# A change to a kernel

A Trainium2 kernel in Tile. Each change is traced through the code before it is run; then its result is given, and at the end why.

## The inputs

From the reference program:

~~~python
D_MODEL = 1024
BATCH = 1
SEQ = 1024
DEPTH = 1
DN_HEADS = 8
DN_HEAD_DIM = 128
DN_W = DN_HEADS * DN_HEAD_DIM
DN_CONV = 4
DN_CHUNK = 64
NSA_HEADS = 16
NSA_GROUPS = 4
NSA_REP = NSA_HEADS // NSA_GROUPS
NSA_HEAD_DIM = 64
NSA_W = NSA_HEADS * NSA_HEAD_DIM
NSA_KV_W = NSA_GROUPS * NSA_HEAD_DIM
CMP_LEN = 32
CMP_STRIDE = 16
CMP_HIDDEN = 2 * NSA_HEAD_DIM
SLC_LEN = 64
SLC_TOPK = 8
WINDOW = 256
ATT_QBLK = 128
SLC_QBLK = 64
D_FF = 4 * D_MODEL
IN_WIDTH = 4 * DN_W + 2 * DN_HEADS + NSA_W + 6 * NSA_KV_W + 3 * NSA_HEADS + 2 * D_MODEL
EPS = 1e-6
NEG = -1e30
FORCE = 1e9
kernel_name = "hybrid_gdn_nsa_parallel_block"
_drawn_inputs = setup_inputs
def setup_inputs(seed: int = 0) -> dict:
    key = jax.random.key(seed)
    ks = jax.random.split(key, 24)
    f32 = jnp.float32
    L = DEPTH
    def nrm(k, shape, scale):
        return jax.random.normal(k, shape, f32) * scale
    def gain(k, n):
        return 1.0 + 0.02 * jax.random.normal(k, (L, n), f32)
    dt = jnp.exp(jax.random.uniform(ks[4], (L, DN_HEADS), f32, math.log(1e-3), math.log(1e-1)))
    flat = CMP_LEN * NSA_HEAD_DIM
    return {
        "x": nrm(ks[0], (BATCH, SEQ, D_MODEL), 1.0),
        "norm_mix": gain(ks[1], D_MODEL),
        "w_in": nrm(ks[2], (L, D_MODEL, IN_WIDTH), D_MODEL ** -0.5),
        "dn_conv": nrm(ks[3], (L, DN_CONV, 3 * DN_W), DN_CONV ** -0.5),
        "dn_a_log": jnp.log(jax.random.uniform(ks[5], (L, DN_HEADS), f32, 1.0, 16.0)),
        "dn_dt_bias": dt + jnp.log(-jnp.expm1(-dt)),
        "dn_out_norm": gain(ks[6], DN_HEAD_DIM),
        "nsa_q_norm": gain(ks[7], NSA_HEAD_DIM),
        "nsa_k_norm_cmp": gain(ks[8], NSA_HEAD_DIM),
        "nsa_k_norm_slc": gain(ks[9], NSA_HEAD_DIM),
        "nsa_k_norm_win": gain(ks[10], NSA_HEAD_DIM),
        "cmp_pos_k": nrm(ks[11], (L, CMP_LEN, NSA_HEAD_DIM), 0.1),
        "cmp_w1_k": nrm(ks[12], (L, flat, CMP_HIDDEN), flat ** -0.5),
        "cmp_w2_k": nrm(ks[13], (L, CMP_HIDDEN, NSA_HEAD_DIM), CMP_HIDDEN ** -0.5),
        "cmp_pos_v": nrm(ks[14], (L, CMP_LEN, NSA_HEAD_DIM), 0.1),
        "cmp_w1_v": nrm(ks[15], (L, flat, CMP_HIDDEN), flat ** -0.5),
        "cmp_w2_v": nrm(ks[16], (L, CMP_HIDDEN, NSA_HEAD_DIM), CMP_HIDDEN ** -0.5),
        "w_proj_dn": nrm(ks[17], (L, DN_W, D_MODEL), DN_W ** -0.5),
        "w_proj_nsa": nrm(ks[18], (L, NSA_W, D_MODEL), NSA_W ** -0.5),
        "w_out": nrm(ks[19], (L, D_MODEL, D_MODEL), D_MODEL ** -0.5),
        "norm_mlp": gain(ks[20], D_MODEL),
        "w_up": nrm(ks[21], (L, D_MODEL, D_FF), D_MODEL ** -0.5),
        "w_down": nrm(ks[22], (L, D_FF, D_MODEL), D_FF ** -0.5),
    }
def setup_inputs(seed=0):
    import zlib
    import numpy as np
    out = dict(_drawn_inputs(seed))
    spreads = {}
    factors = {'norm_mix': 4.202,
     'dn_out_norm': 8.0,
     'nsa_q_norm': 8.0,
     'nsa_k_norm_cmp': 107.304,
     'nsa_k_norm_slc': 24.492,
     'nsa_k_norm_win': 25.612,
     'cmp_pos_k': 8.0,
     'cmp_pos_v': 26.704,
     'norm_mlp': 12.792}
    for name, (base, spread) in spreads.items():
        noise = np.random.default_rng([zlib.crc32(name.encode()), seed]).standard_normal(out[name].shape)
        drawn = base * np.exp(spread * noise) if base else spread * noise
        out[name] = __import__('jax').numpy.asarray(drawn.astype(out[name].dtype))
    for name, factor in factors.items():
        out[name] = (out[name] * factor).astype(out[name].dtype)
    return out
~~~

## The kernel

This version passes the check below. Parts that the changes do not touch are left out, as marked.

~~~python
from contextlib import ExitStack
from types import SimpleNamespace
import numpy as np
import concourse.bass as bass
import concourse.tile as tile
from concourse import mybir
from concourse._compat import with_exitstack
F32 = mybir.dt.float32
F32R = mybir.dt.float32r
BF16 = mybir.dt.bfloat16
AF = mybir.ActivationFunctionType
OP = mybir.AluOpType
AX = mybir.AxisListType
PSUM = bass.MemoryType.PSUM
DRAM = bass.MemoryType.DRAM
S = 1024
D = 1024
NT = 8
# ... lines 19 to 32 left out
def constants():
# ... lines 34 to 61 left out
    bt = pos // 64
    forced = (j == 0) | (j == bt)
    okm = ((j <= bt) & ~forced).astype(f).reshape(128, 128)
    addm = np.where(forced, 1e9, np.where(j <= bt, 0.0, -1e30)).astype(f).reshape(128, 128)
    def far(pos):
        v = np.stack([-f(slope(h)) * (pos - 512).astype(f) for h in range(16)]).reshape(4, 4, -1)
        out = []
        for _ in range(3):
            hi = (v.view(np.uint32) & np.uint32(0xFFFFF000)).view(f)
            out.append(hi)
# ... lines 72 to 87 left out
    for i, names in enumerate(CONST):
# ... lines 89 to 92 left out
        packs.append(np.ascontiguousarray(np.concatenate([parts[k] for k in names], axis=1)))
    return packs, at, kx, kcc
def prep(I):
    f = np.float32
    I = {k: np.asarray(v, dtype=f) for k, v in I.items()}
# ... lines 98 to 110 left out
    cst, _, kx, kcc = constants()
# ... lines 112 to 115 left out
    for n in ("k", "v"):
        cw1.append(I["cmp_w1_" + n][0].reshape(4, 4, 128, 128).transpose(0, 2, 1, 3))
        cpos.append(I["cmp_pos_" + n][0].reshape(16, 128).T)
    cw1, cpos = np.stack(cw1), np.stack(cpos)
    cw2 = np.stack([I[n][0] for n in ("cmp_w2_k", "cmp_w2_v")])
    wd = I["w_down"][0].reshape(32, 128, 2, 512).transpose(0, 2, 1, 3)
    return dict(
        x=con(I["x"][0].T.reshape(8, 128, 1024)), w_dn=units(dn, 32), w_gt=units(gt, 16), w_sm=units(sm, 1)[0], w_cp=units(w[:, 5136:5648], 4), w_nb=con(nb),
        w_pd=units(I["w_proj_dn"][0], 8), w_pn=units(pn, 8), w_o=units(I["w_out"][0], 8), w_u=units(I["w_up"][0], 32),
        w_d=con(wd), cols=con(cols), rows=con(rows), cw1=con(cw1), cpos=con(cpos), cw2=con(cw2),
        cst0=cst[0], cst1=cst[1], cst2=cst[2], kx=kx, kcc=kcc)
@with_exitstack
def body(ctx: ExitStack, tc: tile.TileContext, A, out):
    nc = tc.nc
    V, SC, GP, PE, SY = nc.vector, nc.scalar, nc.gpsimd, nc.tensor, nc.sync
    _, AT, _, _ = constants()
    PL, stacks = SimpleNamespace(), {}
    def pool(n, bufs=1, side="left", **kw):
        stacks[n] = ExitStack()
        setattr(PL, n, stacks[n].enter_context(tc.tile_pool(name=n, bufs=bufs, side=side, **kw)))
    def bank(n, bufs):
        pool(n, bufs, space=PSUM)
    def shut(*names):
        for n in names:
            stacks.pop(n).close()
    cp = ctx.enter_context(tc.tile_pool(name="consts", bufs=1))
    wp = ctx.enter_context(tc.tile_pool(name="wp", bufs=1))
    pool("cq")
    dr = ctx.enter_context(tc.tile_pool(name="scratch", bufs=1, space=DRAM))
    def f(ap):
        return ap.bitcast(F32) if ap.dtype == F32R else ap
    def act(o, i, fn=AF.Copy, **kw):
        return SC.activation(o, i, fn, **kw)
    def mm(o, l, r, start, stop):
        return PE.matmul(o, l, r, start=start, stop=stop, skip_group_check=True)
    def dup(ap, n):
        p = ap.shape[0]
        return ap.rearrange("p (n d) -> p n d", n=n).unsqueeze(2).to_broadcast([p, n, 2, 64])
    def split(src, hi, lo):
        act(hi, src)
        V.tensor_tensor(lo, src, f(hi), OP.subtract)
    def gemm(ps, ks):
        n = len(ks)
        for i, (lh, ll, rh, rl) in enumerate(ks):
            mm(ps, lh, rh, i == 0, False)
            mm(ps, lh, rl, False, False)
            mm(ps, ll, rh, False, i == n - 1)
    cst = {}
    def load_consts(pool, i):
        n = f"cst{i}"
        cst[i] = pool.tile([128, A[n].shape[1]], F32, name=n, bufs=1)
        SY.dma_start(cst[i], A[n])
    def K(n):
        i, o, w = AT[n]
        return cst[i][:, o:o + w]
    bank("ga", 1)
    bank("gb", 1)
    for n in "tsc":
        bank("p" + n, 2)
    pool("hp", side="right")
    pool("pb", side="right")
    pool("pa")
    xs = []
    sm_raw = PL.pa.tile([128, 8, 64], F32, name="smr")
    SY.dma_start(sm_raw, A["w_sm"])
    cols = cp.tile([128, A["cols"].shape[1]], F32, name="cols")
    SY.dma_start(cols, A["cols"])
    for half in range(2):
        for k in range(8):
            xs.append(PL.pa.tile([128, 512], F32, name=f"x{half}{k}"))
            SY.dma_start(xs[-1], A["x"][k, :, half * 512:(half + 1) * 512])
        if half == 0:
            load_consts(cp, 0)
            cp_raw = [wp.tile([128, 4, 128], F32, name="wr", bufs=3) for _ in range(2)]
            for i in range(2):
                SY.dma_start(cp_raw[i], A["w_cp"][0][:, 4 * i:4 * i + 4])
    ident = K("ident")
    rows = cp.tile([128, A["rows"].shape[1]], F32, name="rows")
    SY.dma_start(rows, A["rows"][0].partition_broadcast(128))
    mhalf = cp.tile([128, 64], F32, name="mhalf")
    GP.memset(mhalf, -0.5)
    def rsqrt(o, ss, scale, eps):
# ... lines 198 to 209 stand in the diff
        mm(p, K("ones"), flat(d), True, True)
        return p
    gcd = dr.tile([8, 1024], F32, name="gcd")
    ond = dr.tile([8, 128, 1024], F32, name="ond")
    odd = dr.tile([8, 128, 1024], F32, name="odd")
    mxd = dr.tile([8, 128, 1024], F32, name="mxd")
# ... lines 216 to 222 stand in the diff
    def parts(wr, w=128):
        wh = wp.tile([128, 4, w], F32R, name="wh", bufs=WB)
        wl = wp.tile([128, 4, w], F32R, name="wl", bufs=WB)
        act(wh, wr)
        V.tensor_tensor(wl, wr, f(wh), OP.subtract)
        return [(wh[:, k], wl[:, k]) for k in range(4)]
    def unit(src):
        ks = []
        for i in range(2):
            wr = wp.tile([128, 4, 128], F32, name="wr", bufs=3)
            SY.dma_start(wr, src[:, 4 * i:4 * i + 4])
            ks += parts(wr)
        return ks
    hh = PL.hp.tile([128, 8, S], F32R, name="hh")
    hl = PL.hp.tile([128, 8, S], F32R, name="hl")
    def proj(ps, ks, half):
        sl = slice(half * 512, (half + 1) * 512)
        gemm(ps, [(ks[k][0], ks[k][1], hh[:, k, sl], hl[:, k, sl]) for k in range(8)])
    HALF = [slice(0, 512), slice(512, 1024)]
    turn_g = [0]
    def gtile(w=512):
        turn_g[0] += 1
        if turn_g[0] % 2:
            return PL.gb.tile([128, w], F32, name="g") if hasattr(PL, "gb") else PL.pT.tile([128, w], F32, name="T")
        return PL.ga.tile([128, w], F32, name="g")
    def flat(ap):
        return ap.rearrange("p a b -> p (a b)")
    due = []
    def at(step, rank, fn, *args):
        due.append((step, rank, len(due), fn, args))
    sm = parts(sm_raw[:, 0:4], 64) + parts(sm_raw[:, 4:8], 64)
    rows_r = PL.hp.tile([128, 2, 512], F32, name="rr")
    col_r = PL.hp.tile([128, 8], F32, name="cr")
    def x_part(half, k):
        x = xs[8 * half + k]
        sl = HALF[half]
        act(hh[:, k, sl], x, AF.Copy, scale=cols[:, k:k + 1])
        V.scalar_tensor_tensor(hl[:, k, sl], x, cols[:, k:k + 1], f(hh[:, k, sl]), op0=OP.mult, op1=OP.subtract)
    def x_sums(half):
        sa = [PL.pa.tile([128, 512], F32, name=f"sa{i}") for i in range(2)]
        for k in range(8):
            if k % 4 == 0:
                act(sa[k // 4], xs[8 * half + k], AF.Square)
                continue
            sq = PL.pa.tile([128, 512], F32, name="sq", bufs=4)
            act(sq, xs[8 * half + k], AF.Square)
            (GP if half or k >= 4 else V).tensor_tensor(sa[k // 4], sa[k // 4], sq, OP.add)
        V.tensor_tensor(sa[0], *sa, OP.add)
        return sa[0]
    def x_root(half, sa):
        p = root_rows(sa, PL.ps, "s", PL.pa, col_r[:, 4 * half:4 * half + 4])
        act(rows_r[:, half], p)
    def small_out(half, ps):
        V.tensor_tensor(exT[:, HALF[half]], ps, rows_r[0:64, half], OP.mult)
    def by_block(ap):
        return ap.rearrange("p (b l) -> p b l", l=16)
    def cp_out(u, half, ps):
        x = CX["x", u]
        for q, o in ((slice(0, 64), 0), (slice(64, 128), S - 64)):
            dst = x[q, o:o + S].rearrange("p (l b) -> p b l", b=64)[:, 32 * half:32 * half + 32]
            V.tensor_tensor(dst, by_block(ps[q]), by_block(rows_r[q, half]), OP.mult)
        if half:
            SY.dma_start(x[64:128, 0:S - 64], x[0:64, 64:S])
            SY.dma_start(x[0:64, S:2 * S], x[64:128, S - 64:2 * S - 64])
    CX = {}
    exT = PL.pb.tile([64, S], F32, name="exT")
    CX["x", 0] = PL.pb.tile([128, 2 * S], F32, name="cx")
    p_sm, p_cp = gtile()[0:64], gtile()
    for k in range(8):
        x_part(0, k)
    proj(p_sm, sm, 0)
    CX["w", 0] = parts(cp_raw[0]) + parts(cp_raw[1])
    sa = x_sums(0)
    for k in range(8):
        x_part(1, k)
    proj(p_cp, CX["w", 0], 0)
    x_root(0, sa)
    small_out(0, p_sm)
    cp_out(0, 0, p_cp)
    sa = x_sums(1)
    p_sm, p_cp = [PL.pc.tile([128, 512], F32, name="c") for _ in range(2)]
    proj(p_sm[0:64], sm, 1)
    proj(p_cp, CX["w", 0], 1)
    x_root(1, sa)
    small_out(1, p_sm[0:64])
    cp_out(0, 1, p_cp)
    shut("pa")
# ... lines 310 to 317 left out
    def gating():
# ... lines 319 to 323 left out
        V.tensor_scalar(gates, gates, 0.5, 0.5, op0=OP.mult, op1=OP.add)
        gv = gates.rearrange("p t (h c) -> p t h c", c=3)
        V.tensor_tensor(gv[:, :, :, 0], gv[:, :, :, 0], K("anyv").unsqueeze(2).to_broadcast([128, 8, 16]), OP.mult)
        for qb in range(4):
            sl = pb.tile([128, 4, 32], F32, name="sl", bufs=2)
            V.tensor_copy(sl, ident[:, 32 * qb:32 * qb + 32].unsqueeze(1).to_broadcast([128, 4, 32]))
            pg = PL.ps.tile([128, NT, 4, 4, 3], F32, name="s")
            mm(pg.rearrange("p t g r c -> p (t g r c)"), sl.rearrange("p a b -> p (a b)"),
               gates.rearrange("p t c -> p (t c)"), True, True)
            for hf in range(2):
                for br in range(2):
                    o = slice(64 * hf, 64 * hf + 64)
                    V.tensor_copy(gq[o, br, :, :, qb::4].rearrange("p t g a -> p (t g) a"),
                                  pg[o, :, :, 2 * hf:2 * hf + 2, br + 1].rearrange("p t g a -> p (t g) a"))
        th = pb.tile([128, 8, NT], F32, name="th")
        act(th, ext[:, :, 0:8].rearrange("p t h -> p h t"), AF.Tanh, scale=0.5)
        V.tensor_scalar(beta, th, 0.5, 0.5, op0=OP.mult, op1=OP.add)
        V.tensor_scalar(hbeta, th, 0.25, 0.25, op0=OP.mult, op1=OP.add)
# ... lines 342 to 351 left out
        V.tensor_scalar(s1, e, 2.0, None, op0=OP.add)
# ... lines 353 to 360 left out
        V.scalar_tensor_tensor(ln, ln, 1.0, s1, op0=OP.add, op1=OP.mult)
        V.tensor_scalar(ln, ln, 2.0, None, op0=OP.mult)
        V.scalar_tensor_tensor(ln, xa, 0.0, ln, op0=OP.max, op1=OP.add)
        V.tensor_tensor(ln, ln, na.unsqueeze(2).to_broadcast([128, 8, NT]), OP.mult)
        pg = PL.pc.tile([128, 64], F32, name="c")
        mm(pg, K("tri"), ln.rearrange("p h t -> p (h t)"), True, True)
        act(gc, pg.rearrange("p (h t) -> p h t", t=NT))
        pg = PL.pc.tile([128, 64], F32, name="c")
        mm(pg, K("blk"), ln.rearrange("p h t -> p (h t)"), True, True)
        V.tensor_tensor(ek, pg.rearrange("p (h t) -> p h t", t=NT), gc, OP.subtract)
# ... lines 371 to 373 left out
        pg = PL.pc.tile([64, 128], F32, name="c")
        PE.transpose(pg, gc.rearrange("p h t -> p (h t)"), ident)
        gct = pb.tile([64, 128], F32, name="gct")
        act(gct, pg)
# ... lines 378 to 385 left out
        ps = gtile()
# ... lines 387 to 469 left out
        for half in range(2):
# ... lines 471 to 500 left out
    def t4(name, bufs, n=128):
        return pd.tile([128, 4, n], F32, name=name, bufs=bufs)
    def t2(name, bufs):
        return PL.p2.tile([128, 4, 128], F32, name=name, bufs=bufs)
# ... lines 505 to 513 left out
    def flip(src, pool="pt", name="tp"):
        pt = getattr(PL, pool).tile([128, 4, 128], F32, name=name)
        for i in range(4):
            PE.transpose(pt[:, i, :], src[:, i, :], ident)
# ... lines 518 to 544 left out
    def head(h, s0):
        H = {}
# ... lines 547 to 574 left out
        def k_natural(half):
            sl = S4[half]
            ps = flip(H.pop(("ac", 1, half)))
            sq = t4("tmp", 1)
# ... lines 579 to 620 left out
        def blocks():
# ... lines 622 to 646 left out
        def q_sums(half):
            sq = t4("tmp", 1)
# ... lines 649 to 657 left out
        def k_q(half):
            ac = H.pop(("ac", 0, half))
# ... lines 660 to 665 left out
        def v_natural(half):
            ps = flip(H.pop(("ac", 2, half)))
# ... lines 668 to 705 left out
        def chunk(c):
# ... lines 707 to 711 left out
            o, u, St = H["o", half], H["u", half], H.get("S")
            vn = vns[q]
            ps = PL.pc.tile([128, 128], F32, name="c")
            if St is None:
# ... lines 716 to 719 left out
            if c < 15:
# ... lines 721 to 723 left out
                if St is None:
# ... lines 725 to 728 left out
            mm(ps, H["qk", half].rearrange("p a b -> p (a b)")[:, k:k + 128], vn, St is None, True)
# ... lines 730 to 754 left out
        for half in range(2):
# ... lines 756 to 767 left out
        at(s0 + 5, 0, blocks)
# ... lines 769 to 774 left out
    def fill_rows(src, dst):
        w = {}
        def prep():
            w[0] = unit(src)
# ... lines 779 to 786 left out
    def fill_nb(u):
        w, X = [], {}
        def prep():
            for kp in range(4):
# ... lines 791 to 794 left out
                split(wr, wh, wl)
                w.append((wh, wl))
        def go(t):
# ... lines 798 to 806 left out
            sq = flat(t4("tmp", 1))[:, 0:256]
# ... lines 808 to 814 left out
        def turn(t):
            tk = slice(t * 128, (t + 1) * 128)
            x = X.pop(t)
# ... lines 818 to 836 left out
    for h in range(NDN):
# ... lines 838 to 840 left out
        fills = gts if h == 7 else nbs[6:] if h == 6 else [nbs[h], gts.pop(0)]
# ... lines 842 to 847 left out
    def tail_b():
        shut("pb")
        pool("pf", side="right")
        pool("p2", side="right")
        for i in range(2):
            vns.append(PL.p2.tile([128, 128], F32, name=f"vn{i}", bufs=1))
            GP.memset(vns[i], 0.0)
    def tail_c():
        shut("pc", "ps", "pt", "gb", "pd", "p2")
# ... lines 857 to 860 left out
    def tail_d():
        shut("pf", "hp")
# ... lines 863 to 905 left out
    def keys_half(g, c):
        ks, kd, _ = kk[g]
        sl = slice(c * 512, (c + 1) * 512)
        src = nsd[4 + g // 2:8:2, 64 * (g % 2):64 * (g % 2) + 64, sl].rearrange("b p t -> p b t")
        ra, rb = [PL.pn.tile([128, 2, 512], F32, name=n) for n in ("ra", "rb")]
        SY.dma_start(ra[0:64], src)
        SY.dma_start(ra[64:128], A["kx"][g, :, :, sl].rearrange("b p t -> p b t"))
        SY.dma_start(rb[0:64], src)
        SY.dma_start(rb[64:128], src)
# ... lines 915 to 921 left out
    def queries(g, t):
        raw = PL.pn.tile([128, 4, 128], F32, name="qraw", bufs=3)
        src = nsd[8 + 2 * g:10 + 2 * g, :, t * 128:(t + 1) * 128].rearrange("a (r d) t -> d (a r) t", r=2)
        SY.dma_start(raw[0:64], src)
        SY.dma_start(raw[64:128], src)
# ... lines 927 to 934 left out
    def item(i, g, t):
# ... lines 936 to 939 left out
        for br in range(2):
            t0 = 0 if br == 0 else max(0, t - 2)
            spans.append((t0, t + 1 - t0))
# ... lines 943 to 1048 left out
        def weights(br, k):
# ... lines 1050 to 1054 left out
            mm(g2(ps), ks[:, br, kt], g2(qc()), False, cap is None)
            if cap is not None:
# ... lines 1057 to 1063 left out
            elif ("sum", br) in X:
                adds.tensor_tensor(X["sum", br], X["sum", br], P, OP.add)
            elif ("one", br) in X:
                X["sum", br] = s = PL.pr.tile([128, 4, 128], F32, name=f"sum{br}", bufs=2 - br)
                adds.tensor_tensor(s, X.pop(("one", br)), P, OP.add)
            else:
                X["one", br] = P
        def values(br, k, first, last):
            vv = kk[g][2]
            P = X.pop((br, k))
# ... lines 1074 to 1134 left out
    def dn_rows(half):
        D_["o", half] = oh, ol = [PL.pr.tile([128, 8, 512], F32R, name=n) for n in ("oh", "ol")]
        for k in range(0, 8, 2):
            raw = PL.pn.tile([128, 2, 512], F32, name="ra" if k % 4 else "rb")
            SY.dma_start(raw, odd[k:k + 2, :, half * 512:half * 512 + 512].rearrange("a p t -> p a t"))
            split(raw, oh[:, k:k + 2], ol[:, k:k + 2])
# ... lines 1141 to 1145 left out
        if j == 0:
            D_["y"] = PL.ga.tile([128, 512], F32, name="g")
        for k in (2 * j, 2 * j + 1):
            mm(D_["y"], ks[k][0], oh[:, k], k == 0, False)
            mm(D_["y"], ks[k][0], ol[:, k], False, False)
            mm(D_["y"], ks[k][1], oh[:, k], False, k == 7)
    def dn_gate(half, c):
        sl = slice(half * 512, half * 512 + 512)
        th = PL.pr.tile([128, 512], F32, name="th", bufs=1)
        SY.dma_start(th, gtd[c, :, sl])
        V.scalar_tensor_tensor(th, th, 1.0, D_["y"], op0=OP.add, op1=OP.mult)
        SY.dma_start(mxd[c, :, sl], th)
    seq = [(g, t) for g in range(NG) for t in range(8)]
    for half in range(2):
        at3(0.2 + 16 * half, dn_rows, half)
        for c in range(8):
            e = 1.5 + 2 * (8 * half + c)
            if half and c >= 6:
                e = 22 + 2 * c
            at3(e - 0.5, dn_weights, half, c)
            for j in range(4):
                at3(e + j / 2, dn_part, half, c, j)
            at3(e + 1.8, dn_gate, half, c)
    at(END, -8, sparse_setup)
    for i, (g, t) in enumerate(seq):
        item(i, g, t)
    for e in sorted(due, key=lambda e: e[:3]):
        e[3](*e[4])
    shut("pn", "cq")
    pool("pw", 4)
    pool("py", 4)
    shut("po", "pm", "pT", "pS", "ga", "pr")
    pool("pf", 4, side="right")
    bank("pq", 4)
    def big(right):
        return (PL.pf if right else PL.pe).tile([128, 8, 512], F32R, name="big")
    def t512(p, name, bufs=None):
        return p.tile([128, 512], F32, name=name, **({} if bufs is None else dict(bufs=bufs)))
    rows_o, mixes, ks = [], [], {}
    for half in range(2):
        rows_o.append([PL.py.tile([128, 8, 512], F32R, name="o") for _ in range(2)])
        mixes.append([big(True) for _ in range(2)])
    def ns_rows(half):
        for k in range(8):
            raw = t512(PL.pw, "a11")
            SY.dma_start(raw, ond[k, :, HALF[half]])
            split(raw, rows_o[half][0][:, k], rows_o[half][1][:, k])
    def ns_merge(c, half):
        if c not in ks:
            ks[c] = unit(A["w_pn"][c])
        oh, ol = rows_o[half]
        mh, ml = mixes[half]
        th, md = t512(PL.pw, "a12"), t512(PL.pw, "a21")
        SY.dma_start(th, gtd[8 + c, :, HALF[half]])
        SY.dma_start(md, mxd[c, :, HALF[half]])
        py = t512(PL.pq, "V")
        gemm(py, [(*ks[c][k], oh[:, k], ol[:, k]) for k in range(8)])
        V.scalar_tensor_tensor(th, th, 1.0, py, op0=OP.add, op1=OP.mult)
        GP.tensor_tensor(md, md, th, OP.add)
        act(mh[:, c], md, AF.Copy, scale=0.5)
        V.scalar_tensor_tensor(ml[:, c], md, 0.5, f(mh[:, c]), op0=OP.mult, op1=OP.subtract)
    ns_rows(0)
    for c, half in [(0, 0), (1, 0), (0, 1), (1, 1)] + [(c, half) for c in range(2, 8) for half in range(2)]:
        if (c, half) == (1, 0):
            ns_rows(1)
        ns_merge(c, half)
    shut("py")
    pool("pe", 3)
    pool("p5")
    x1, sums = [[], []], [None, None]
    CB = 3
    def out_proj(half, c):
        mh, ml = mixes[half]
        if half == 0 or c >= CB:
            ks[c] = unit(A["w_o"][c])
        x = t512(PL.p5, "c", 8) if half else t512(PL.pw, "a12" if c < 4 else "a21")
        x1[half].append(x)
        SY.dma_start(x, A["x"][c, :, HALF[half]])
        ps = t512(PL.pq, "V")
        gemm(ps, [(*ks[c][k], mh[:, k], ml[:, k]) for k in range(8)])
# ... lines 1226 to 1239 stand in the diff
    def parts_of(n, src, i, eng=V):
        act(R[n][:, i], src)
        sub(R[n][:, 4 + i], src, f(R[n][:, i]), eng)
    def norm_first(r):
        R["raw"] = raw = f(big(False))
        R["B11"], R["B21"] = big(True), big(True)
        for k in range(8):
            V.scalar_tensor_tensor(raw[:, k], x1[0][k], cols[:, 8 + k:9 + k], r, op0=OP.mult, op1=OP.mult)
            parts_of("B21" if k >= 4 else "B11", raw[:, k], k % 4)
    def norm_second(r):
        raw = R["raw"]
        R["T2"], R["T3"] = big(True), big(True)
        b12, b22, t = [], [], []
        def head(j):
            b12.append(t512(PL.p5, "b", 4))
            V.scalar_tensor_tensor(b12[j], x1[1][j], cols[:, 8 + j:9 + j], r, op0=OP.mult, op1=OP.mult)
            sub(raw[:, j], b12[j], raw[:, j], V)
            b22.append(t512(PL.p5, "c", 8))
            V.scalar_tensor_tensor(b22[j], x1[1][4 + j], cols[:, 12 + j:13 + j], r, op0=OP.mult, op1=OP.mult)
        def second(j):
            t.append(t512(PL.p5, "c", 8))
            sub(t[j], b22[j], raw[:, j], V)
            parts_of("T2", t[j], j)
        head(0)
        for j in range(4):
            if j < 3:
                head(j + 1)
            second(j)
        yield
        for j in range(4):
            sub(b12[j], b22[j], b12[j])
            parts_of("T3", b12[j], j)
        R["T4"], R["T1"] = big(False), big(False)
        for j in range(4):
            sub(raw[:, 4 + j], raw[:, 4 + j], t[j])
            parts_of("T4", raw[:, 4 + j], j)
        yield
        for j in range(4):
            parts_of("T1", raw[:, j], j)
        R["B22"] = big(False)
# ... lines 1280 to 1289 stand in the diff
            src = {1: a11, 2: a12, 4: a22, 7: a11, 5: a21, 3: a12}[p]
        if p == 5:
            GP.tensor_tensor(a21, a21, a22, OP.add)
# ... lines 1293 to 1321 stand in the diff
        if p in (1, 2, 4, 5):
            ps = t512(PL.pq, "Q" if p == 1 else "V")
            if p in (1, 5):
                U[n, "q" if p == 1 else "w"] = ps
        else:
            ps = U[n, "w" if p == 3 else "q"]
        for k in range(4):
            ck = slice(k * 128, (k + 1) * 128)
            first, last = k == 0 and p in (1, 2, 4, 5), k == 3
# ... lines 1331 to 1410 stand in the diff
            mm(ps, wl[:, cj], ah, False, i == J - 1)
# ... lines 1412 to 1423 stand in the diff
        if (half, c) == (1, CB):
            norm_first(root(0))
    todo = list(order)
    ready = 0
    def run_up(q):
        nonlocal ready
        while ready < min(len(order), q + 1 + LEAD):
            up_prep(*order[ready])
            ready += 1
        up_mm(*order[q])
    END_U = order.index((NP - 1, 7))
    for q in range(len(order)):
        if q == 2:
            second = norm_second(root(1))
        if q in (2, 7, 8):
            next(second)
        run_up(q)
# ... lines 1441 to 1462 stand in the diff
    import concourse.bacc as _bacc
    from concourse.bass_utils import run_bass_kernel_spmd as _run
    arrays = prep(inputs)
    nc = _bacc.Bacc("TRN2", target_bir_lowering=False, num_devices=1)
    A, feed = {}, {}
    for n in _INS:
        feed[f"in_{n}_dram"] = arrays[n]
        A[n] = nc.dram_tensor(f"in_{n}_dram", arrays[n].shape, F32, kind="ExternalInput").ap()
    out = nc.dram_tensor("out_0_dram", (D, S), F32, kind="ExternalOutput").ap()
    with tile.TileContext(nc) as tc:
        body(tc, A, out)
    r = _run(nc, [feed], core_ids=[0])
    return np.ascontiguousarray(r.results[0]["out_0_dram"].reshape(D, S).T).reshape(1, S, D)
~~~

## The check

Each version is built for the chip and then run in the instruction-level simulator with its race detector on. The run must end, and the outputs must be finite and agree with the reference within bounds. A version can fail by a data race, a semaphore race, a deadlock, NaN or inf, wrong values, a read of memory that it has not written, or a refusal by the build. The simulator fills memory that was never written with NaN and refuses most reads of bytes that still belong to an earlier tile. Tile gives a tile its slot at its first write; tiles of one tag take their slots in the order in which the code first writes them, while other ready work may be reordered; a deadlock over slots is found when the kernel is built.

## Change 1, to the kernel above

~~~diff
--- before.py
+++ after.py
@@ -198,12 +198,13 @@
         n = ss.shape[1]
         V.tensor_scalar(o, ss, scale, eps, op0=OP.mult, op1=OP.add)
         GP.tensor_tensor(o, o, mhalf[:ss.shape[0], :n], OP.pow)
-    def root_rows(sa, ps, tag, sb, r4):
+    def root_rows(sa, ps, tag, sb, r4, rd=None):
         p = ps.tile([128, 512], F32, name=tag)
         for i in range(4):
             mm(p[:, i:i + 1], sa[:, i * 128:(i + 1) * 128], K("ones")[:, 0:1], True, True)
         rsqrt(r4, p[:, 0:4], 1.0 / D, EPS)
-        d = sb.tile([128, 4, 128], F32, name="rd", bufs=1)
+        d = sb.tile([128, 512], F32, name="rd" if rd is None else "tmp", bufs=rd or 1)
+        d = d.rearrange("p (a b) -> p a b", a=4)
         V.tensor_tensor(d, ident.unsqueeze(1).to_broadcast([128, 4, 128]),
                         r4.unsqueeze(2).to_broadcast([128, 4, 128]), OP.mult)
         p = ps.tile([128, 512], F32, name=tag)
@@ -216,7 +217,7 @@
     gtd = dr.tile([16, 128, 1024], F32, name="gtd")
     nsd = dr.tile([16, 128, 1024], F32, name="nsd")
     x1d = dr.tile([8, 128, 1024], F32, name="x1d")
-    acd = dr.tile([32, 128, 1024], F32, name="acd")
+    acd = dr.tile([16, 7, 128, 512], F32, name="acd")
     nvd = dr.tile([2, 1024, 256], F32, name="nvd")
     asc = [dr.tile([NT, ASTR], F32, name=f"asc{i}") for i in range(2)]
     xzs = [dr.tile([2, NT, ASTR], F32, name=f"xzs{i}") for i in range(2)]
@@ -1226,14 +1227,14 @@
         V.tensor_tensor(x, x, ps, OP.add)
         SY.dma_start(x1d[c, :, HALF[half]], x)
         if c == 0:
-            sums[half] = t512(PL.p5, "sa", 2)
+            sums[half] = t512(PL.p5, "u", 4)
             act(sums[half], x, AF.Square)
         else:
             sq = t512(PL.pw, "tmp", 2)
             act(sq, x, AF.Square)
             (V if half else GP).tensor_tensor(sums[half], sums[half], sq, OP.add)
     def root(half):
-        return root_rows(sums[half], PL.pq, "Q", PL.p5, PL.p5.tile([128, 4], F32, name="r4", bufs=1))
+        return root_rows(sums[half], PL.pq, "Q", PL.pw, PL.p5.tile([128, 4], F32, name="r4", bufs=1), 2)
     def sub(o, a, b, eng=None):
         (eng or GP).tensor_tensor(o, a, b, OP.subtract)
     R = {}
@@ -1280,10 +1281,10 @@
         for j in range(4):
             parts_of("B22", b22[j], j, GP)
         yield
-    def weights_of(blocks, p):
+    def weights_of(blocks, p, home):
         a11, a12, a21, a22 = [blocks.get(b) for b in ("a11", "a12", "a21", "a22")]
         if p == 6:
-            t = t512(PL.pw, "tmp", 2)
+            t = t512(home, "tmp", 2)
             sub(t, a22, a11, V)
             src = t
         else:
@@ -1293,29 +1294,49 @@
         wh = wp.tile([128, 512], F32R, name="wh", bufs=WB)
         wl = wp.tile([128, 512], F32R, name="wl", bufs=WB)
         split(src, wh, wl)
-        if p == 1:
-            sub(a11, a11, a21)
         if p == 6:
             sub(a12, a12, t)
         return wh, wl
     W = {}
-    def up_load(n):
-        W[n] = {}
-        for i in range(2):
-            for k in range(2):
-                a = t512(PL.pw, f"a{i + 1}{k + 1}")
+    def up_load(n, *blocks):
+        for b in blocks:
+            if n < NP:
+                i, k = int(b[1]) - 1, int(b[2]) - 1
+                a = t512(PL.pw, b, 2 if b == "a22" else None)
                 SY.dma_start(a.rearrange("p (a b) -> p a b", a=4), A["w_u"][2 * n + i][:, 4 * k:4 * k + 4])
-                W[n][f"a{i + 1}{k + 1}"] = a
+                W[n, b] = a
     SIDE = {1: "B11", 2: "B21", 6: "T2", 4: "T4", 7: "T3", 5: "T1", 3: "B22"}
-    U, F_ = {}, {}
+    U, F_, H, rest = {}, {}, {}, []
     def up_prep(n, p):
+        if p == 1 and n < 4:
+            up_load(n, "a11", "a21", "a12")
+            if n < 2:
+                up_load(n, "a22")
+        w = {b: W.get((n, b)) for b in ("a11", "a12", "a21", "a22")}
+        F_[n, p] = weights_of(w, p, PL.pw)
         if p == 1:
-            up_load(n)
-        F_[n, p] = weights_of(W[n], p)
-    def up_out(n, i, half, x):
+            sub(w["a11"], w["a11"], w["a21"])
+        if p == 5:
+            up_load(n + 2, "a22")
+            if n >= 2:
+                up_load(n + 2, "a11", "a21", "a12")
+    def up_out(n, p, x):
         act(x, x, AF.Relu)
         act(x, x, AF.Square)
-        SY.dma_start(acd[2 * n + i, :, HALF[half]], x)
+        H[n, p] = x
+        if p:
+            SY.dma_start(acd[n, p - 1], x)
+        else:
+            rest.append(n)
+    def up_sums(n):
+        b11, b21, b22, b12 = [H.pop((n, p)) for p in (1, 2, 3, 0)]
+        sub(b11, b12, b11, V)
+        t = t512(PL.p5, "c", 8)
+        sub(t, b22, b11, V)
+        sub(b12, b22, b12)
+        sub(b21, b21, t)
+        for p, x in [(7, b12), (5, b11), (6, t), (4, b21)]:
+            SY.dma_start(acd[n, p - 1], x)
     def up_mm(n, p):
         wh, wl = F_.pop((n, p))
         b = R[SIDE[p]]
@@ -1331,80 +1352,69 @@
             mm(ps, wh[:, ck], b[:, k], first, False)
             mm(ps, wh[:, ck], b[:, 4 + k], False, False)
             mm(ps, wl[:, ck], b[:, k], False, last)
+        n_sum = rest.pop() if rest else None
         if p in (1, 6, 7):
-            U[n, p] = x = t512(PL.p5, "b", 4) if p == 1 else t512(PL.p5, "c", 8)
+            U[n, p] = x = t512(PL.p5, *{1: ("u", 4), 6: ("b", 4), 7: ("c", 8)}[p])
             act(x, ps)
-        elif p == 2:
-            x = U.pop((n, 1))
-            V.tensor_tensor(x, x, ps, OP.add)
-            up_out(n, 0, 0, x)
         elif p == 4:
             x = t512(PL.p5, "c", 8)
             V.tensor_tensor(x, U[n, 7], ps, OP.add)
-            up_out(n, 1, 0, x)
+            up_out(n, 2, x)
         else:
-            x = U.pop((n, 7 if p == 5 else 6))
+            x = U.pop((n, {2: 1, 5: 7, 3: 6}[p]))
             V.tensor_tensor(x, x, ps, OP.add)
-            up_out(n, int(p == 5), 1, x)
+            up_out(n, {2: 1, 5: 3, 3: 0}[p], x)
+        if n_sum is not None:
+            up_sums(n_sum)
     NP, LEAD = 16, 4
     order = [(n, p) for n in range(4) for p in (1, 2)]
     for n in range(NP):
-        order += [(n, 6)] + [(n - 1, 3)] * (n > 0) + [(n, 7), (n, 4)]
-        order += [(n + 3, 1)] * (0 < n < NP - 3) + [(n, 5)] + [(n + 3, 2)] * (0 < n < NP - 3)
+        order += [(n, p) for p in (1, 2) if n >= 4]
+        order += [(n, 6)] + [(n - 1, 3)] * (n > 0) + [(n, p) for p in (7, 4, 5)]
     order.append((NP - 1, 3))
-    J = 4
-    NC = NP // J
-    dorder = []
-    for n in range(NC):
-        dorder += [(n, 1)] + [(n - 1, 3)] * (n > 0) + [(n, p) for p in (2, 6, 4, 7, 5)]
-    dorder.append((NC - 1, 3))
-    dorder = [(n, i, p) for n, p in dorder for i in range(J)]
+    J, NC = 8, 2
+    turns = [(1, 2, 6, 5, 7, 3, 4), (1, 5, 6, 3, 7, 2, 4)]
+    dorder = [(n, i, p) for n in range(NC) for p in turns[n] for i in range(J)]
+    ADDS = {1: [(0, 0)], 2: [(0, 0)], 6: [(0, 1)], 4: [(1, 0)], 7: [(1, 0), (1, 1)], 5: [(1, 1)], 3: [(0, 1)]}
+    LAST = {7: "a11", 3: "a12", 5: "a21", 4: "a22"}
+    RING = 6
     DW, DB, G_, DP, X1 = {}, {}, {}, {}, {}
-    LAST = {"a11": 7, "a12": 3, "a21": 5, "a22": 5, "b11": 5, "b12": 7, "b21": 4, "b22": 3}
     def down_load(n, i, b):
-        if n >= NC:
-            return
-        k = 2 * (J * n + i)
-        if b[0] == "a":
-            t = t512(PL.pw, b)
+        if n < NC:
+            k = 2 * (J * n + i)
             m, d = int(b[1]) - 1, int(b[2]) - 1
+            DW[n, i, b] = t = t512(PL.pg if d == 0 else PL.ph, b, J)
             SY.dma_start(t, A["w_d"][k + d, m])
-            DW[n, i, b] = t
-        else:
-            t = t512(PL.pg if b[2] == "1" else PL.ph, b, 4)
-            d, h = int(b[1]) - 1, int(b[2]) - 1
-            SY.dma_start(t, acd[k + d, :, HALF[h]])
-            DB[n, i, b] = t
-    def down_prep(n, i, p):
-        wgt = weights_of({b: DW.get((n, i, b)) for b in LAST}, p)
-        b11, b12, b21, b22 = [DB.get((n, i, b)) for b in ("b11", "b12", "b21", "b22")]
-        if p == 6:
-            t = t512(PL.pg, "bt", 2)
-            sub(t, b22, b11)
-            src = t
-        else:
-            src = {1: b11, 2: b21, 4: b21, 7: b12, 5: b11, 3: b22}[p]
-        if p == 7:
-            sub(b12, b22, b12)
-        ah = PL.pg.tile([128, 512], F32R, name="ah", bufs=6)
-        al = PL.pg.tile([128, 512], F32R, name="al", bufs=6)
-        split(src, ah, al)
-        if p == 1:
-            sub(b11, b12, b11)
-        if p == 6:
-            sub(b21, b21, t)
+    def down_side(q):
+        if q < len(dorder):
+            n, i, p = dorder[q]
+            DB[q] = t = t512(PL.pg, "bb", RING)
+            SY.dma_start(t, acd[J * n + i, p - 1])
+    def down_prep(q):
+        n, i, p = dorder[q]
+        w = {b: DW.get((n, i, b)) for b in ("a11", "a12", "a21", "a22")}
+        wgt = weights_of(w, p, PL.ph)
+        ah = PL.pg.tile([128, 512], F32R, name="ah", bufs=5)
+        al = PL.pg.tile([128, 512], F32R, name="al", bufs=5)
+        split(DB.pop(q), ah, al)
+        if n and p == 1:
+            sub(w["a11"], w["a11"], w["a21"])
+        e = q - J - 5
+        if 0 <= e < J:
+            sub(DW[0, e, "a11"], DW[0, e, "a11"], DW[0, e, "a21"])
         G_[n, i, p] = wgt, (ah, al)
-        for b, q in LAST.items():
-            if q == p:
-                down_load(n + 1, i, b)
+        if p in LAST:
+            down_load(n + 1, i, LAST[p])
+        down_side(q + RING)
     def down_mm(n, i, p):
         (wh, wl), (ah, al) = G_.pop((n, i, p))
+        at_ = turns[n].index(p)
         fresh = p in (1, 2, 4, 5)
         key = {1: "q", 6: "q", 7: "q", 5: "w", 3: "w"}.get(p, "v")
         if fresh and i == 0:
-            DP[n, key] = [t512(PL.pq, "Q" if p == 1 else "V") for _ in range(4)]
+            DP[key] = [t512(PL.pq, "QV"[(at_ + n) % 2]) for _ in range(4)]
         for j in range(4):
-            ps = DP[n, key][j]
+            ps = DP[key][j]
             cj = slice(j * 128, (j + 1) * 128)
             mm(ps, wh[:, cj], ah, fresh and i == 0, False)
             mm(ps, wh[:, cj], al, False, False)
@@ -1412,12 +1422,11 @@
         if i < J - 1:
             return
         for j in range(4):
-            for m, h in {1: [(0, 0)], 2: [(0, 0)], 6: [(0, 1)], 4: [(1, 0)], 7: [(1, 0), (1, 1)], 5: [(1, 1)],
-                         3: [(0, 1)]}[p]:
+            for m, h in ADDS[p]:
                 c = 4 * m + j
                 x = X1[c, h]
-                V.tensor_tensor(x, x, DP[n, key][j], OP.add)
-                if n == NC - 1 and p == {(0, 0): 2, (0, 1): 3, (1, 0): 7, (1, 1): 5}[m, h]:
+                V.tensor_tensor(x, x, DP[key][j], OP.add)
+                if n == NC - 1 and not any((m, h) in ADDS[o] for o in turns[n][at_ + 1:]):
                     SY.dma_start(out[c * 128:(c + 1) * 128, HALF[h]], x)
     for half, c in [(half, c) for c in range(CB) for half in range(2)] + [(half, c) for half in range(2) for c in range(CB, 8)]:
         out_proj(half, c)
@@ -1441,22 +1450,32 @@
         if q == END_U:
             shut("pf")
             pool("pg", side="right")
-    shut("p5", "pe")
+            for i in range(J):
+                down_load(0, i, "a11")
+                if i < RING:
+                    down_side(i)
+    shut("p5", "pe", "pw")
     pool("ph")
-    for b in ("a11", "b11", "a21", "b12", "a12", "b21", "a22", "b22"):
+    for i in range(J):
+        down_load(0, i, "a12")
+        if i % 2:
+            c = i // 2
+            X1[c, 0] = t512(PL.ph, f"x{c}0", 1)
+            SY.dma_start(X1[c, 0], x1d[c, :, HALF[0]])
+    for b in ("a21", "a22"):
         for i in range(J):
             down_load(0, i, b)
-    for h in range(2):
-        for c in range(8):
+    for h, m in [(1, 0), (1, 1), (0, 1)]:
+        for c in range(4 * m, 4 * m + 4):
             X1[c, h] = t512(PL.ph, f"x{c}{h}", 1)
             SY.dma_start(X1[c, h], x1d[c, :, HALF[h]])
     ready = 0
     for q in range(len(dorder)):
         while ready < min(len(dorder), q + 1 + LEAD):
-            down_prep(*dorder[ready])
+            down_prep(ready)
             ready += 1
         down_mm(*dorder[q])
-    shut("pg", "ph", "pw", "pq")
+    shut("pg", "ph", "pq")
 _INS = ["x", "w_dn", "w_gt", "w_sm", "w_cp", "w_nb", "w_pd", "w_pn", "w_o", "w_u", "w_d", "cols", "rows", "cw1", "cpos",
         "cw2", "cst0", "cst1", "cst2", "kx", "kcc"]
 def kernel(**inputs):
~~~

### Trace

1. Hunks in order.
   - `root_rows`: optional `rd`; the diagonal tile becomes [128, 512], viewed as [128, 4, 128].
   - `acd`: shape becomes `[16, 7, 128, 512]`, one plane per product.
   - `sums` move to tag `u` (4 slots); `root` uses `PL.pw` tag `tmp`.
   - `weights_of`: gains `home`; the update `a11 -= a21` moves out to the callers.
   - Up path: loads are per block, `a22` has 2 slots, `H` and `rest` are new, `up_sums` writes the combined sides to DRAM.
   - `order` changes; J=8, NC=2, `turns` gives one product order per n.
   - Down path: sides come from `acd` through a 6-slot ring `bb`; PSUM tags are picked by turn parity.
   - Tail: early loads into `pg`, `pw` shut early, loads of `X1` reordered.

2. Is the `root_rows` tile legal? The first callers pass no `rd`, so they get `name="rd"`, bufs 1, in `PL.pa`. The later ones get `tmp`, 2 slots, the count that `sq` uses. The view `"p (a b) -> p a b"` with a=4 gives [128, 4, 128], which `flat(d)` flattens again. The operands are SBUF tiles on VectorE, and the same diagonal is built.

3. Do the `u` slots suffice? `sums[0]` and `sums[1]` take two; `U[0,1]` at q=0 and `U[1,1]` at q=2 take the others. `U[2,1]` at q=4 needs a sum released: `root(0)` ran before the loop and `norm_second(root(1))` runs at q=2. `H[0,1]` is popped by `up_sums(0)` in the step (1,7), well before `(4,1)`. No cycle appears.

4. Does `a22` with 2 slots block? `up_load(n, "a22")` runs at p=1 for n=0 and 1. Afterwards `up_load(n + 2, "a22")` is issued in the prep of p=5, after that prep has added `a22` into `a21`. Products 6 and 4 of the same n come earlier in `order`. The slot's readers all precede the new write in code order. For n>=4, `a11`, `a21` and `a12` come from the p=5 prep of n-2, before p=1 of n. At n=2 the a12 slot of n=0 is wanted: (0,3) was prepared in trip n=1. Closed.

5. The up weights: `sub(w["a11"], w["a11"], w["a21"])` follows the split of p=1, and `a21` changes only at p=5. Then p=6 forms a22-(a11-a21), p=7 uses a11-a21, and p=3 uses a12 minus the p=6 term. Product 2 always precedes 6 in `order`, so it sees the plain a12. The up products are as before.

6. Who writes each plane of `acd`? `up_out(n, p, x)` writes planes 0 (p=2, as b11), 1 (p=4, b21) and 2 (p=5, b22). At p=3 it is called with 0, takes the `else`, and only does `rest.append(n)`. Planes 3 to 6 come solely from `up_sums`: `[(7, b12), (5, b11), (6, t), (4, b21)]`, each to `acd[n, p - 1]`.

7. Does `up_sums` run for every n? Its one call is `if n_sum is not None: up_sums(n_sum)`, with `n_sum = rest.pop() if rest else None` taken before the branch that calls `up_out`.
   - First trip: (0,3) appends 0; the next product (1,7) pops it and sums it.
   - Middle: (7,3) appends 7 in trip 8; (8,7) pops it.
   - Last: (14,3) comes after (15,6); (15,7) pops 14. Then (15,4) and (15,5) find `rest` empty. `order.append((NP - 1, 3))` makes (15,3) the final product: `n_sum` is read first, as None, and then `rest` becomes [15].
   
   The loop `for q in range(len(order))` ends there. The lines after it are `shut("p5", "pe", "pw")`, `pool("ph")` and loads. Lines 1424 to 1440 are printed and contain no other call. So `acd[15, 3]` to `acd[15, 6]` have no writer.

8. Are they read? `down_side` does `SY.dma_start(t, acd[J * n + i, p - 1])` for every element of `dorder`. With n=1, i=7 the row is 15. `turns[1]` is `(1, 5, 6, 3, 7, 2, 4)`, so p=5 reads plane 4, p=6 plane 5, p=7 plane 6 and p=4 plane 3. The first is q = 56+8+7 = 71, plane 4 of row 15. No guard but `q < len(dorder)` (112) stands in the way. This load fetches DRAM that nothing has written, and the split and matmul then use it.

9. The down weights. For n=0 (1,2,6,5,7,3,4): `e = q - J - 5` subtracts a21 at q=13 to 20; p=6 i=0 is at q=16 and i=7 at q=23, so each is ready, and p=5 changes a21 only from q=24. Product 2 at q=8 to 15 precedes the a12 change at p=6. For n=1, p=6 runs `sub(a12, a12, t)` at position 2, p=3 uses that at position 3, and p=2 at position 5 takes `2: a12`, now the changed block. Its side, plane 1, is still plain b21. So the product added at `(0, 0)` would be (a12 - t)·b21, not a12·b21: a second fault, in values.

10. PSUM in the down path: n=0 gives p=1 Q, p=2 V, p=5 V at position 3, p=4 Q at position 6 after p=7 ended the Q group. n=1 gives p=1 V, p=5 Q, p=2 Q at position 5 after p=3 ended, p=4 V after p=7. Four tiles of each tag are eight banks. The PSUM page of the Trainium skill gives 8 banks of 2 KiB, and each group starts with its own start flag.

11. Rings and pools: `bb` has 6 slots, and `down_side(q + RING)` follows the split of q. `ah` has 5 slots for a lead of 4. `pg` holds 16+16+12+20 = 64 KiB where `pf` held four 16 KiB tiles. `WB` is set in lines left out, so the `wh` count is not judged. `pf` closes after (15,7); the remaining sides T4, T1 and B22 were made by `big(False)` in `pe`. `shut("p5", "pe", "pw")` closes in reverse order of opening.

12. Weighing. Two faults hold on every schedule. The read at q=71 comes in the second turn of n=1, before the wrong product 2 in the sixth, and it concerns bytes without any writer, so it should be met first. The unwritten bytes could instead be reported as NaN, since memory never written is filled with it; the cause would still be the unwritten read. The forecast is a failure by a read of scratch DRAM that `up_sums(15)` was to fill.

Verdict before the run: it reads memory that it has not written, or goes out of bounds (chance of passing: 3 in 100).

### Result

The version produced NaN or inf.

~~~text
NonfiniteError: acd_143 has 65536 nan elements, 100%
~~~

## Trying a fix

Steps 7 and 8 name it: `acd_143` is scratch `acd`, and 65536 is 128 x 512, one whole plane, as row 15 lacks `up_sums(15)`. Popping `rest` after the loop supplies it. Step 9's late product 2 in `turns[1]` needs moving before product 6.

~~~diff
--- before.py
+++ after.py
@@ -1374,5 +1374,5 @@
     order.append((NP - 1, 3))
     J, NC = 8, 2
-    turns = [(1, 2, 6, 5, 7, 3, 4), (1, 5, 6, 3, 7, 2, 4)]
+    turns = [(1, 2, 6, 5, 7, 3, 4), (1, 2, 6, 5, 7, 3, 4)]
     dorder = [(n, i, p) for n in range(NC) for p in turns[n] for i in range(J)]
     ADDS = {1: [(0, 0)], 2: [(0, 0)], 6: [(0, 1)], 4: [(1, 0)], 7: [(1, 0), (1, 1)], 5: [(1, 1)], 3: [(0, 1)]}
@@ -1455,4 +1455,5 @@
                 if i < RING:
                     down_side(i)
+    up_sums(rest.pop())
     shut("p5", "pe", "pw")
     pool("ph")
~~~

After the loop `rest` holds 15 alone, and `p5` is still open with a free `c` slot, so planes 3 to 6 of row 15 get written before any load of them. In the second turn product 2 now reads plain `a12`; by parity, products 1 and 4 take V, 2 and 5 take Q, each after its predecessor ends. Residual risk: a later fault in the down path that the NaN hid. Chance of passing: 85 in 100.

The patched version passed the check.

The check passes, which bears out the drain after the loop; the patched version was not run on a chip. It cures both faults: row 15 gets its sums before any load, and product 2 precedes the update of `a12`. It gives up the new product order of n=1. The `turns` hunk was not tested alone; a copy of plain `a12`, if SBUF has room for it, would also keep that operand right.

## Why change 1 failed

The deciding rule comes from the code and the check: a plane that no line writes keeps the simulator's NaN fill, and no ordering of the loads can supply it. On a chip the fault is real too, since the kernel would multiply whatever lay in that DRAM. The earlier kernel stored every hidden block directly and formed the sums in `down_prep`, so nothing was left pending.

The second fault has its own rule: an update in place has to follow the last reader of the old value, unless a copy keeps that value. The earlier `dorder` kept product 2 before product 6.

The trace in hindsight. The forecast was right in cause, decided by step 7, with step 8 for the read. It ranked an unwritten-read report first, while the message reports NaN, which step 12 named as the alternative.

The second fault, step 9, holds by the code, and the patched version puts product 2 before product 6. Its wrong value was not run on its own. Step 11 left `WB` open as unprinted; the version was built and reached the simulator, and a deadlock over slots is found at the build, so the `wh` and `wl` slots did not deadlock.

To carry over. Where a change defers work to the next loop trip through a pending list, run the last trip by hand and check that something drains the final entry before its results are read. When the product order also changes, check each in-place operand update against every later use.
